# A change to a kernel

A Trainium2 kernel in Tile. Each change is traced through the code before it is run; then its result is given, and at the end why.

## The inputs

From the reference program:

~~~python
D_MODEL = 1024
BATCH = 1
SEQ = 512
DEPTH = 2
HEAD_DIM = 64
SB_HEADS = D_MODEL // (4 * HEAD_DIM)
SWA_HEADS = D_MODEL // (2 * HEAD_DIM)
SWA_KV_HEADS = SWA_HEADS // 4
ML_HEADS = D_MODEL // (4 * HEAD_DIM)
SB_WIDTH = SB_HEADS * HEAD_DIM
SWA_WIDTH = SWA_HEADS * HEAD_DIM
SWA_KV_WIDTH = SWA_KV_HEADS * HEAD_DIM
ML_WIDTH = ML_HEADS * HEAD_DIM
MIX_WIDTH = SB_WIDTH + SWA_WIDTH + ML_WIDTH
IN_SPLITS = (SB_WIDTH, SB_WIDTH, SB_WIDTH, SWA_WIDTH, SWA_KV_WIDTH, SWA_KV_WIDTH,
             2 * ML_WIDTH, ML_WIDTH, ML_HEADS, ML_HEADS, ML_WIDTH)
N_IN = sum(IN_SPLITS)
BLOCK = 128
WINDOW = 128
ML_CHUNK = 128
CONV_WIDTH = 4
NUM_BUCKETS = 32
MAX_DISTANCE = 128
MEM_TOKENS = 256
XATTN_HEADS = 4
XATTN_HEAD_DIM = D_MODEL // XATTN_HEADS
D_FF = ((8 * D_MODEL // 3 + 255) // 256) * 256
ALPHA = (2 * DEPTH) ** 0.25
BETA = (8 * DEPTH) ** -0.25
LN_EPS = 1e-5
kernel_name = "hybrid_sb_swa_mlstm_macaron_deepnorm"
_drawn_inputs = setup_inputs
def setup_inputs(seed: int = 0) -> dict:
    key = jax.random.key(seed)
    ks = jax.random.split(key, 22)
    f32 = jnp.float32
    def dense(k, shape, fan_in, scale=1.0):
        return jax.random.normal(k, shape, f32) * (scale * fan_in ** -0.5)
    return {
        "x": jax.random.normal(ks[0], (BATCH, SEQ, D_MODEL), f32),
        "mem": jax.random.normal(ks[1], (BATCH, MEM_TOKENS, D_MODEL), f32),
        "ffn1_w_in": dense(ks[2], (DEPTH, D_MODEL, 2 * D_FF), D_MODEL),
        "ffn1_w_out": dense(ks[3], (DEPTH, D_FF, D_MODEL), D_FF, BETA),
        "mix_w_in": dense(ks[4], (DEPTH, D_MODEL, N_IN), D_MODEL),
        "ml_conv_w": dense(ks[5], (DEPTH, CONV_WIDTH, 2 * ML_WIDTH), CONV_WIDTH),
        "ml_conv_b": 0.01 * jax.random.normal(ks[6], (DEPTH, 2 * ML_WIDTH), f32),
        "ml_i_bias": 0.1 * jax.random.normal(ks[7], (DEPTH, ML_HEADS), f32),
        "ml_f_bias": jnp.linspace(3.0, 6.0, ML_HEADS, dtype=f32)[None, :]
                     + 0.1 * jax.random.normal(ks[8], (DEPTH, ML_HEADS), f32),
        "ml_norm_g": 1.0 + 0.01 * jax.random.normal(ks[9], (DEPTH, ML_WIDTH), f32),
        "swa_sinks": 0.5 * jax.random.normal(ks[10], (DEPTH, SWA_HEADS), f32),
        "rel_bias": 0.1 * jax.random.normal(ks[11], (NUM_BUCKETS, SWA_HEADS), f32),
        "mix_w_out": dense(ks[12], (DEPTH, MIX_WIDTH, D_MODEL), MIX_WIDTH, BETA),
        "xattn_w_q": dense(ks[13], (DEPTH, D_MODEL, D_MODEL), D_MODEL),
        "xattn_w_kv": dense(ks[14], (DEPTH, D_MODEL, 2 * D_MODEL), D_MODEL),
        "xattn_w_o": dense(ks[15], (DEPTH, D_MODEL, D_MODEL), D_MODEL, BETA),
        "ffn2_w_in": dense(ks[16], (DEPTH, D_MODEL, 2 * D_FF), D_MODEL),
        "ffn2_w_out": dense(ks[17], (DEPTH, D_FF, D_MODEL), D_FF, BETA),
        "ln_g": 1.0 + 0.01 * jax.random.normal(ks[18], (DEPTH, 4, D_MODEL), f32),
        "ln_b": 0.01 * jax.random.normal(ks[19], (DEPTH, 4, D_MODEL), f32),
    }
def setup_inputs(seed=0):
    import zlib
    import numpy as np
    out = dict(_drawn_inputs(seed))
    spreads = {}
    factors = {'ml_conv_b': 8.0, 'ml_i_bias': 8.0, 'ml_norm_g': 8.0, 'swa_sinks': 8.0, 'rel_bias': 8.0}
    for name, (base, spread) in spreads.items():
        noise = np.random.default_rng([zlib.crc32(name.encode()), seed]).standard_normal(out[name].shape)
        drawn = base * np.exp(spread * noise) if base else spread * noise
        out[name] = __import__('jax').numpy.asarray(drawn.astype(out[name].dtype))
    for name, factor in factors.items():
        out[name] = (out[name] * factor).astype(out[name].dtype)
    return out
~~~

## The kernel

This version passes the check below. Parts that the changes do not touch are left out, as marked.

~~~python
import math
from contextlib import ExitStack
import concourse.bass as bass
import concourse.tile as tile
from concourse import mybir
F32 = mybir.dt.float32
F32R = mybir.dt.float32r
AF = mybir.ActivationFunctionType
ALU = mybir.AluOpType
P = 128
S = 512
D = 1024
KT = D // P
NT = S // P
DFF = 2816
FT = DFF // P
DEPTH = 2
MEM = 256
MT = MEM // P
SWH = 8
MLH = 4
SCR = 10
M2K = 44
NB = 32
ALPHA = (2 * DEPTH) ** 0.25
LN_EPS = 1e-5
class Thread:
    def __init__(self, gen, banks):
        self.gen, self.banks, self.ready, self.on = gen, banks, 0.0, False
class Net:
    def __init__(self, ctx, tc, A, out):
        self.ctx, self.tc, self.nc, self.A, self.out = ctx, tc, tc.nc, A, out
        nc = tc.nc
        self.const = ctx.enter_context(tc.tile_pool(name="const", bufs=1))
        self.per = ctx.enter_context(tc.tile_pool(name="per", bufs=1))
        self.wp = ctx.enter_context(tc.tile_pool(name="wp", bufs=1))
        self.sm = ctx.enter_context(tc.tile_pool(name="sm", bufs=1))
        self.ps = ctx.enter_context(tc.tile_pool(name="ps", bufs=8, space=bass.MemoryType.PSUM))
        self.uid = 0
        self.now = 0.0
        self.threads = []
        self.tbanks = 0
        self.x_nat = self.per.tile([P, NT, D], F32, name="x_nat")
        c = self.const
        self.ident = c.tile([P, P], F32, name="ident")
        nc.gpsimd.memset(self.ident, 0.0)
        nc.gpsimd.affine_select(out=self.ident, in_=self.ident, compare_op=ALU.not_equal, fill=1.0,
                                base=0, pattern=[[-1, P]], channel_multiplier=1)
        self.mhalf = c.tile([P, 1], F32, name="mhalf")
        nc.gpsimd.memset(self.mhalf, -0.5)
    def nm(self, s):
        self.uid += 1
        return f"{s}_{self.uid}"
    def bank(self, dt=F32):
        return self.ps.tile([P, 512], dt, tag="ps", name=self.nm("ps"))
    def scr(self, shape=(P, S)):
        return self.sm.tile(list(shape), F32, tag="scr", name=self.nm("scr"), bufs=SCR)
    def m2k(self, name, shape=(P, S), dt=F32):
        return self.mx.tile(list(shape), dt, tag="m2k", name=self.nm(name), bufs=M2K)
    def new_xT(self):
        self.xTH = self.per.tile([P, KT, S], F32R, tag="xT", name=self.nm("xTH"), bufs=2)
        self.xTL = self.per.tile([P, KT, S], F32R, tag="xT", name=self.nm("xTL"), bufs=2)
    def mm(self, out, l, r, start, stop, **k):
        n = out.free_size()
        self.now += max(n / 2.4, 107) / 1e3 if l.dtype == F32R else max(4 * n / 2.4, 215) / 1e3
        self.nc.tensor.matmul(out, l, r, start=start, stop=stop, **k)
    def tp(self, out, i, ident=None):
        self.now += 0.107
        self.nc.tensor.transpose(out, i, self.ident if ident is None else ident)
    def mm3(self, out, lH, lL, rH, rL, start, stop, **k):
        self.mm(out, lH, rH, start, False, **k)
        self.mm(out, lH, rL, False, False, **k)
        self.mm(out, lL, rH, False, stop, **k)
    def spawn(self, gen, banks):
        self.threads.append(Thread(gen, banks))
# ... lines 76 to 90 left out
    def step(self, t):
        try:
            lat = next(t.gen)
            t.ready = self.now + lat
        except StopIteration:
            self.threads.remove(t)
    def drain(self, upto=0):
        while len(self.threads) > upto:
            self.tick()
            on = [t for t in self.threads if t.on]
            if on and len(self.threads) > upto:
                self.now = max(self.now, min(t.ready for t in on))
    def weight(self, pieces, shape, share=False):
        nc = self.nc
        raw = self.wp.tile([P] + shape, F32, tag="raw", name=self.nm("raw"), bufs=4)
        for sl, src in pieces:
            nc.sync.dma_start(raw[sl], src)
        H = self.wp.tile([P] + shape, F32R, tag="wH", name=self.nm("wH"), bufs=4)
        L = self.wp.tile([P] + shape, F32R, tag="wL", name=self.nm("wL"), bufs=4)
        nc.scalar.copy(H, raw)
        if share:
            k = shape[0] // 2
            nc.vector.tensor_sub(L[:, :k], raw[:, :k], H[:, :k].bitcast(F32))
            nc.gpsimd.tensor_sub(L[:, k:], raw[:, k:], H[:, k:].bitcast(F32))
        else:
            nc.vector.tensor_sub(L, raw, H.bitcast(F32))
        return H, L
    def w_cols(self, w, c0, n=P, share=False):
        return self.weight([((slice(None),), w[:, c0:c0 + n].rearrange("(k p) n -> p k n", p=P))], [KT, n], share)
    def w_rows(self, w, k0, nk, c0, n=512):
        return self.weight([((slice(None),), w[k0 * P:(k0 + nk) * P, c0:c0 + n]
                             .rearrange("(k p) n -> p k n", p=P))], [nk, n])
    def proj_T(self, out, W, t0, t1, src=None):
        H, L = W
        xH, xL = src or (self.xTH, self.xTL)
        for k in range(KT):
            self.mm3(out[:, t0:t1], H[:, k], L[:, k], xH[:, k, t0:t1], xL[:, k, t0:t1], k == 0, k == KT - 1)
            if k % 2:
                self.tick()
    def split(self, H, L, src):
        self.nc.scalar.copy(H, src)
        self.nc.vector.tensor_sub(L, src, H.bitcast(F32))
    def transpose_x(self, t):
        for h in range(2):
            b = self.bank()
            for k in range(4):
                kk = 4 * h + k
                self.tp(b[:, k * P:(k + 1) * P], self.x_nat[:, t, kk * P:(kk + 1) * P])
            bb = b.rearrange("p (k n) -> p k n", k=4)
            sl = (slice(None), slice(4 * h, 4 * h + 4), slice(t * P, (t + 1) * P))
            self.split(self.xTH[sl], self.xTL[sl], bb)
    def ln_load(self, l, i):
        gb = []
        for h in range(2):
            for n in ("ln_g", "ln_b"):
                w = self.scr()
                self.nc.sync.dma_start(w, self.A[n][l, i:i + 1, h * 512:(h + 1) * 512].broadcast_to([P, 512]))
                gb.append(w)
        return gb
    def ln_half(self, t, c, y, scale, st):
        nc = self.nc
        xs = self.x_nat[:, t, c * 512:(c + 1) * 512]
        nc.vector.scalar_tensor_tensor(xs, y, scale, xs, ALU.mult, ALU.add)
        nc.vector.bn_stats(st[:, c, :], xs)
    def ln_norm(self, t, st, gb):
        nc = self.nc
        mv = self.sm.tile([P, 2], F32, tag="mv", name=self.nm("mv"), bufs=3)
        nc.vector.bn_aggr(mv, st)
        ve = self.sm.tile([P, 1], F32, tag="ve", name=self.nm("ve"), bufs=3)
        nc.vector.tensor_scalar_add(ve, mv[:, 1:2], LN_EPS / ALPHA ** 2)
        rs = self.sm.tile([P, 1], F32, tag="rs", name=self.nm("rs"), bufs=3)
# ... lines 162 to 167 left out
    def out_proj(self, hH, hL, wsrc, scale, l, lni, nxt, tail=4, drain_at=0):
        nk = len(hH)
        sts = [self.sm.tile([P, 2, 6], F32, tag="st", name=self.nm("st"), bufs=5) for _ in range(NT)]
        gr = [(k, min(2, nk - k)) for k in range(0, nk, 2)]
        gb = None
        for c in range(2):
            banks = [self.bank() for _ in range(NT)]
            ntail = tail if c == 1 else 0
            def mms(t, k0, n, W):
                for k in range(n):
                    kk = k0 + k
                    ts = slice(t * P, (t + 1) * P)
                    self.mm3(banks[t], hH[kk][:, ts], hL[kk][:, ts], W[0][:, k], W[1][:, k],
                             kk == 0, kk == nk - 1)
            for gi, (k0, n) in enumerate(gr[:len(gr) - ntail]):
                if c == 0 and gi == drain_at:
                    self.drain()
                W = wsrc(k0, n, c)
                for t in range(NT):
                    mms(t, k0, n, W)
                    self.tick()
            if c == 0:
                gb = self.ln_load(l, lni)
                for t in range(NT):
                    self.ln_half(t, 0, banks[t], scale, sts[t])
        Ws = [(k0, n, wsrc(k0, n, 1)) for k0, n in gr[len(gr) - tail:]]
        if nxt is not None:
            self.new_xT()
        for t in range(NT):
            for gi, (k0, n, W) in enumerate(Ws):
                if gi == tail - 1 and t >= 2 and nxt is not None:
                    self.transpose_x(t - 2)
                mms(t, k0, n, W)
            self.ln_half(t, 1, banks[t], scale, sts[t])
            self.ln_norm(t, sts[t], gb)
            if nxt is None:
                for h in range(2):
                    hs = slice(h * 512, (h + 1) * 512)
                    self.nc.sync.dma_start(self.out[t * P:(t + 1) * P, hs], self.x_nat[:, t, hs])
        if nxt is not None:
            self.enter(nxt)
    def enter(self, nxt):
        for i, _ in enumerate(nxt.early()):
            if i < 2:
                self.transpose_x(2 + i)
        nxt.early_done = True
    def load_x(self, nxt):
        nc = self.nc
        for t in range(NT):
            if t == 2 and isinstance(nxt, Ffn):
                nxt.prefetch()
            nc.sync.dma_start(self.x_nat[:, t, :], self.A["x"][0, t * P:(t + 1) * P, :])
        self.new_xT()
        self.transpose_x(0)
        self.transpose_x(1)
        self.enter(nxt)
    def run(self, stages=None):
# ... lines 225 to 229 left out
        A = self.A
# ... lines 231 to 240 left out
    def swa_bias(self):
        nc, A, c = self.nc, self.A, self.const
        self.biasT = c.tile([P, SWH, 2 * P], F32, name="biasT")
        with self.tc.tile_pool(name="biasp", bufs=1) as bp, \
                self.tc.tile_pool(name="biasd", bufs=1, space=bass.MemoryType.DRAM) as dp:
            hot = bp.tile([NB, P], F32, name="hot")
            nc.sync.dma_start(hot, A["bucket_hot"])
            rb = bp.tile([NB, SWH], F32, name="rb")
            nc.sync.dma_start(rb, A["rel_bias"])
            lb = bp.tile([NB, SWH, P], F32, name="lb")
            nc.vector.tensor_copy(lb, rb[:, :, None].broadcast_to([NB, SWH, P]))
            for h in range(SWH):
                b = self.bank()
                nc.tensor.matmul(b[:, :P], lb[:, h], hot, start=True, stop=True)
                F = bp.tile([P, 383], F32, tag="F", name=self.nm("F"), bufs=3)
                nc.gpsimd.memset(F, -1e30)
                nc.vector.tensor_copy(F[:, P:2 * P], b[:, :P])
                d = dp.tile([P * 383], F32, tag="biasD", name=self.nm("biasD"), bufs=SWH)
# ... lines 259 to 261 left out
    def mixer_consts(self):
        nc, A, c = self.nc, self.A, self.const
        f = c.tile([P, P], F32, name="tri_f")
        nc.gpsimd.memset(f, -1.0)
        self.nones = c.tile([P, P], F32R, name="nones")
# ... lines 267 to 269 left out
        self.ntri = c.tile([P, P], F32R, name="ntri")
        nc.vector.tensor_copy(self.ntri, f)
        self.selp = c.tile([MLH, 2, P], F32, name="selp")
        nc.vector.tensor_copy(self.selp.rearrange("h p (a n) -> h (p a) n", a=2),
                              self.ident[:MLH, :4, None].broadcast_to([MLH, 4, 64]))
        self.chunk1 = c.tile([MLH, S], F32, name="chunk1")
# ... lines 276 to 278 left out
        for l in range(DEPTH):
# ... lines 280 to 285 left out
            cwT = c.tile([P, 4, 8], F32, name=self.nm("cwT"))
            nc.vector.tensor_copy(cwT[:, :, :5], b[:, :32].rearrange("p (j n) -> p j n", n=8)[:, :, :5])
            ib = c.tile([MLH, 1], F32, name=self.nm("ib"))
            fb = c.tile([MLH, 1], F32, name=self.nm("fb"))
            nc.sync.dma_start(ib, A["ml_i_bias"][l].rearrange("(h o) -> h o", o=1))
            nc.sync.dma_start(fb, A["ml_f_bias"][l].rearrange("(h o) -> h o", o=1))
            sk = c.tile([P, SWH], F32, name=self.nm("sk"))
            nc.sync.dma_start(sk, A["swa_sinks"][l:l + 1].broadcast_to([P, SWH]))
            self.mix_small.append((cwT, ib, fb, sk))
class Ffn:
    def __init__(self, net, l, w_in, w_out, lni):
        self.net, self.l, self.w_in, self.w_out, self.lni = net, l, w_in, w_out, lni
    def pair(self, f):
        n = self.net
        return (n.w_cols(self.w_in, f * P), n.bank()), (n.w_cols(self.w_in, DFF + f * P), n.bank())
    def prefetch(self):
        self.W0 = self.net.w_cols(self.w_in, 0, share=True)
    def early(self):
        n = self.net
        self.first = []
        for f in range(2):
            for part in range(2):
                W = getattr(self, "W0", None) if f + part == 0 else None
                W, b = W or n.w_cols(self.w_in, part * DFF + f * P, share=True), n.bank()
                n.proj_T(b, W, 0, 256)
                self.first.append((W, b))
                yield
    def body(self, nxt):
        n, nc = self.net, self.net.nc
        with n.tc.tile_pool(name=n.nm("ffn"), bufs=1) as fp:
            hH = fp.tile([P, FT, S], F32R, name=n.nm("hH"))
            hL = fp.tile([P, FT, S], F32R, name=n.nm("hL"))
            def act(f, pa, pb):
                s = n.scr()
                nc.scalar.activation(s, pa, AF.Silu)
                nc.vector.tensor_mul(s, s, pb)
                n.split(hH[:, f], hL[:, f], s)
            for f in range(FT):
                bs = []
                for part in range(2):
                    if f < 2:
                        W, b = self.first[2 * f + part]
                        n.proj_T(b, W, 256, 512)
                    else:
                        W, b = n.w_cols(self.w_in, part * DFF + f * P), n.bank()
# ... lines 331 to 333 left out
            n.out_proj([hH[:, f] for f in range(FT)], [hL[:, f] for f in range(FT)],
                       lambda k0, k, c: n.w_rows(self.w_out, k0, k, c * 512), 0.5 / ALPHA, self.l, self.lni, nxt)
class Mixer:
    def __init__(self, net, l):
        self.net, self.l = net, l
        self.w_in, self.w_out = net.A["mix_w_in"][l], net.A["mix_w_out"][l]
    def early(self):
        n = self.net
        self.first = []
        for j in range(4):
            W, b = n.w_cols(self.w_in, 1536 + j * P, share=True), n.bank()
            n.proj_T(b, W, 0, 256)
            self.first.append((W, b))
            yield
    def body(self, nxt):
        n, nc, w_in = self.net, self.net.nc, self.w_in
        l = self.l
        n.mx_ctx = ExitStack()
        n.mx = n.mx_ctx.enter_context(n.tc.tile_pool(name=n.nm("mx"), bufs=1))
        self.cwT, self.ib, self.fb, self.sk = n.mix_small[l]
        m2k = n.m2k
# ... lines 355 to 364 left out
        self.gn = n.sm.tile([P, NT, 8], F32, tag="gn", name=n.nm("gn"), bufs=1)
        def ev1(t, b):
            nc.scalar.copy(self.gn[:, t], b[:, 384:392])
            nc.vector.tensor_copy(self.vx[t // 2][:, t % 2, :, 0:64], b[:, 128:384].rearrange("p (h n) -> p h n", n=64))
            nc.scalar.copy(self.v_sw[:, t], b[:, 0:128])
# ... lines 370 to 375 left out
        self.ySB = [[m2k("ySB", dt=F32R) for _ in range(2)] for _ in range(2)]
        self.yML = [[m2k("yML", dt=F32R) for _ in range(2)] for _ in range(2)]
        n.spawn(self.mlstm(), 3)
        def ev2(t, b):
            nc.vector.tensor_copy(self.v_sb[t // 2][:, t % 2], b[:, 0:256])
            e = n.scr([P, 256])
            nc.scalar.activation(e, b[:, 256:512], AF.Exp, scale=-1.0)
            nc.scalar.activation(e, e, AF.Ln, bias=1.0)
            nc.scalar.activation(e, e, AF.Exp, scale=-1.0)
            nc.gpsimd.tensor_mul(self.og[t // 2][:, t % 2], e, self.ng)
# ... lines 386 to 388 left out
        for p in range(2):
            for dst, c0, sc, parts in ((self.q_sb, 0, 0.125, "HL"), (self.k_sb, 256, 1.0, "HH")):
                W, b = n.w_cols(w_in, c0 + p * P), n.bank()
                n.proj_T(b, W, 0, S)
                dst.append(self.stack(b, sc, parts))
            for h in (2 * p, 2 * p + 1):
                n.spawn(self.sb_head(h), 3)
        W, b = n.w_cols(w_in, 1280), n.bank()
# ... lines 397 to 399 left out
        for i in range(4):
            W = n.weight([((slice(None), slice(None), slice(64 * a, 64 * a + 64)),
                           w_in[:, 768 + 64 * (i + 4 * a):832 + 64 * (i + 4 * a)]
                           .rearrange("(k p) n -> p k n", p=P)) for a in range(2)], [KT, P])
            b = n.bank()
            n.proj_T(b, W, 0, S)
            self.q_sw.append(self.stack(b, 0.125, "HL"))
        self.ySW = [[m2k("ySW", dt=F32R) for _ in range(4)] for _ in range(2)]
        for nn in range(NT):
            for g in range(2):
# ... lines 410 to 413 left out
        def wsrc(k0, nk, c):
            cs = slice(c * 512, (c + 1) * 512)
            if k0 < 4:
                return n.w_rows(self.w_out, 0 if k0 == 0 else 6, 2, c * 512)
            i = k0 - 4
            return n.weight([((slice(64 * a, 64 * a + 64),),
                              self.w_out[256 + 256 * a + 64 * i:384 + 256 * a + 64 * i, cs]
                              .rearrange("(k p) n -> p k n", p=64)) for a in range(2)], [2, 512])
        n.drain(8)
        n.out_proj(ys[0], ys[1], wsrc, 1.0 / ALPHA, l, 1, nxt, drain_at=2)
        if not isinstance(nxt, Xattn):
            n.mx_ctx.close()
    def stack(self, b, scale, parts):
        n, nc = self.net, self.net.nc
        out = [n.m2k("st", dt=F32R) for _ in range(2)]
        rest = n.m2k("stL", dt=F32R) if parts == "HH" else None
        for a in range(2):
            own, other = slice(64 * a, 64 * a + 64), slice(64 - 64 * a, 128 - 64 * a)
            t = out[a]
            nc.scalar.mul(t[own], b[own], scale)
            nc.vector.scalar_tensor_tensor(t[other] if rest is None else rest[own], b[own], scale,
                                           t[own].bitcast(F32), ALU.mult, ALU.subtract)
            if rest is not None:
                nc.gpsimd.tensor_copy(t[other], t[own].bitcast(F32))
        return out + ([] if rest is None else [rest])
    def conv(self, j, b):
        n, nc, cwT = self.net, self.net.nc, self.cwT
        acc = n.scr([P, S])
        nc.scalar.activation(acc, b, AF.Identity, bias=cwT[:, j, 4:5], scale=cwT[:, j, 3:4])
        for tap in (2, 1, 0):
            d = 3 - tap
            nc.vector.scalar_tensor_tensor(acc[:, d:], b[:, :S - d], cwT[:, j, tap:tap + 1], acc[:, d:], ALU.mult,
                                           ALU.add)
        q = n.m2k("qkml")
        nc.scalar.activation(q, acc, AF.Silu)
        if j >= 2:
            nc.gpsimd.tensor_scalar_mul(q, q, 0.125)
        return q
    def natural(self, pieces, width, evac):
        n, w_in = self.net, self.w_in
        bs = [n.bank() for _ in range(NT)]
        for k0 in range(0, KT, 2):
            ps, o = [], 0
            for c0, w in pieces:
                ps.append(((slice(None), slice(None), slice(o, o + w)),
                           w_in[k0 * P:(k0 + 2) * P, c0:c0 + w].rearrange("(k p) n -> p k n", p=P)))
                o += w
            H, L = n.weight(ps, [2, width])
            for t in range(NT):
                ts = slice(t * P, (t + 1) * P)
                for k in range(2):
                    kk = k0 + k
                    n.mm3(bs[t][:, :width], n.xTH[:, kk, ts], n.xTL[:, kk, ts], H[:, k], L[:, k],
                          kk == 0, kk == KT - 1)
# ... lines 468 to 470 left out
    def sb_head(self, h):
# ... lines 472 to 478 left out
        def front(j):
            q0 = j * P
            W = S - q0
            z[j] = n.bank()
            n.mm(z[j][:, :W], kHH[:, q0:q0 + P], qT[:, q0:], True, False)
            n.mm(z[j][:, :W], kL[r, q0:q0 + P], qT[r, q0:], False, True)
            a = n.scr([P, W])
            nc.scalar.activation(a, z[j][:, :W], AF.Abs)
            nc.scalar.activation(a, a, AF.Exp, scale=-1.0)
            nc.scalar.activation(a, a, AF.Ln, bias=1.0)
            nc.vector.scalar_tensor_tensor(a, z[j][:, :W], 0.0, a, ALU.max, ALU.add)
            nc.gpsimd.affine_select(out=a[:, :P], in_=a[:, :P], compare_op=ALU.is_gt, fill=0.0, base=0,
                                    pattern=[[1, P]], channel_multiplier=-1)
            o = 256 if j == 3 else 0
            H, L = sH[min(j, 2)][:, o:o + W], sL[min(j, 2)][:, o:o + W]
            nc.vector.tensor_copy(H, a)
            nc.vector.tensor_sub(L, a, H.bitcast(F32))
            sp[j] = (H, L)
        def back(j):
            W = S - j * P
            acc = dict(skip_group_check=True)
            for i in range(3, j, -1):
                off = (i - j) * P
                n.mm(z[j][:, off:W], self.net.nones, sp[i][0], False, False, **acc)
                n.mm(z[j][:, off:W], self.net.nones, sp[i][1], False, False, **acc)
            n.mm(z[j][:, :W], self.net.ntri, sp[j][0], False, False, **acc)
            n.mm(z[j][:, :W], self.net.ntri, sp[j][1], False, True, **acc)
            w = n.scr([P, W])
            nc.scalar.activation(w, z[j][:, :W], AF.Exp)
            nc.gpsimd.affine_select(out=w[:, :P], in_=w[:, :P], compare_op=ALU.is_gt, fill=0.0, base=0,
                                    pattern=[[1, P]], channel_multiplier=-1)
            return w
        o = n.bank()
        def av(j, w):
            n.mm(o[:, j * P:], self.v_sb[j // 2][:, j % 2, hp * P:(hp + 1) * P], w, j == 3, j == 0,
                 skip_group_check=True)
        yield 5.0
        front(3)
        front(2)
        yield 6.0
        w = back(3)
        front(1)
        yield 2.5
        av(3, w)
        w = back(2)
        front(0)
        yield 3.0
        av(2, w)
        yield 4.0
        w = back(1)
        yield 2.5
        av(1, w)
        w = back(0)
        yield 3.0
        av(0, w)
        n.split(self.ySB[0][hp][r], self.ySB[1][hp][r], o[r])
    def swa_unit(self, nn, g):
        n, nc, sk = self.net, self.net.nc, self.sk
        nb = 1 if nn == 0 else 2
        ns = slice(nn * P, (nn + 1) * P)
        W = nb * P
        kc = (nn - nb + 1) * P
        r = slice(64 * g, 64 * g + 64)
        def small(tag):
            return n.sm.tile([P, 4], F32, tag=tag, name=n.nm(tag), bufs=3)
        yield 3.0
        m = small("swm")
        lt = [n.scr([P, 2, 256]) for _ in range(2)]
        lg = [lt[i // 2][:, i % 2, :W] for i in range(4)]
        for i2 in range(2):
            b = n.bank()
            for i in (2 * i2, 2 * i2 + 1):
                o = (i % 2) * 256
                q = self.q_sw[i][g]
                n.mm(b[:, o:o + W], q[:, ns], self.k_sw[g][:, kc:kc + W], True, False)
                n.mm(b[:, o:o + W], q[r, ns], self.k_sw[2][r, kc:kc + W], False, True)
            for i in (2 * i2, 2 * i2 + 1):
                o = (i % 2) * 256
                nc.vector.tensor_tensor_reduce(lg[i], b[:, o:o + W], n.biasT[:, 4 * g + i, 2 * P - W:], 1.0,
                                               sk[:, 4 * g + i:4 * g + i + 1], ALU.add, ALU.max, m[:, i:i + 1])
        nm = small("swnm")
        nc.vector.tensor_scalar_mul(nm, m, -1.0)
        es = small("swes")
        nc.vector.tensor_sub(es, sk[:, 4 * g:4 * g + 4], m)
        nc.scalar.activation(es, es, AF.Exp)
        den = small("swden")
        for i in range(4):
            nc.scalar.activation(lg[i], lg[i], AF.Exp, bias=nm[:, i:i + 1], accum_out=den[:, i:i + 1])
        nc.vector.tensor_add(den, den, es)
        nc.vector.reciprocal(den, den)
        for i in range(4):
            nc.vector.tensor_scalar_mul(lg[i], lg[i], den[:, i:i + 1])
        yield 6.0
        ob = None
        pTs = []
        for blk in range(nb):
            b = n.bank()
            for i in range(4):
                n.tp(b[:, i * P:(i + 1) * P], lg[i][:, blk * P:(blk + 1) * P])
            pT = n.scr()
            nc.scalar.copy(pT, b)
            pTs.append(pT)
        yield 1.5
        ob = n.bank()
        for blk in range(nb):
            n.mm(ob, self.v_sw[:, nn - nb + 1 + blk], pTs[blk], blk == 0, blk == nb - 1)
        for i in range(4):
            n.split(self.ySW[0][i][r, ns], self.ySW[1][i][r, ns], ob[r, i * P:(i + 1) * P])
    def mlstm(self):
        n, nc = self.net, self.net.nc
        V, ACT, G = nc.vector, nc.scalar, nc.gpsimd
        qk, vx, gn = self.qk_ml, self.vx, self.gn
        R4 = [MLH, S]
        def row(name):
            return n.m2k(name, R4)
        def chunks(ap):
            return ap.rearrange("h (c n) -> h c n", c=NT)
        def end(ap):
            return chunks(ap)[:, :, P - 1:P]
        def small(tag, shape):
            return n.sm.tile(shape, F32, tag=tag, name=n.nm(tag), bufs=1)
# ... lines 600 to 611 left out
        nb = row("nb")
# ... lines 613 to 618 left out
        M = row("M")
# ... lines 620 to 654 left out
        Cb = [n.sm.tile([P, 2, 65], F32, tag="Cb", name=n.nm("Cb"), bufs=2) for _ in range(2)]
# ... lines 656 to 661 left out
        def scores(c):
# ... lines 663 to 666 left out
            E = n.m2k("E", [P, MLH, P])
# ... lines 668 to 677 left out
            for a in range(2):
                V.tensor_mul(Ep[:, a], Ep[:, a], sb[a][:, :2 * P].rearrange("p (h n) -> p h n", h=2))
            return E
        def keys(c):
            cs = slice(c * P, (c + 1) * P)
            kb = n.bank()
            wk = n.scr([P, MLH, 64])
            for p in range(2):
                n.tp(kb[:, p * P:(p + 1) * P], qk[2 + p][:, cs])
            V.tensor_tensor(wk, kb[:, :2 * P].rearrange("p (a n) -> p a n", a=MLH),
                            col[:, 1, c][:, :, None].broadcast_to([P, MLH, 64]), ALU.mult)
            return wk
        yield 2.0
        for c in range(NT):
            E = scores(c)
# ... lines 693 to 717 left out
            dn = n.sm.tile([P, MLH, 1], F32, tag="mldn", name=n.nm("mldn"), bufs=2)
# ... lines 719 to 740 left out
class Xattn:
    def __init__(self, net, l):
        self.net, self.l = net, l
        self.w_q, self.w_o = net.A["xattn_w_q"][l], net.A["xattn_w_o"][l]
    @staticmethod
    def memory(n, l):
        nc, w_kv = n.nc, n.A["xattn_w_kv"][l]
        mem = n.per.tile([P, 2, KT, MEM], F32R, tag="xT", name=n.nm("memT"), bufs=2)
        mH, mL = mem[:, 0], mem[:, 1]
        for m in range(MT):
            mn = n.wp.tile([P, D], F32, tag="raw", name=n.nm("mn"), bufs=4)
            nc.sync.dma_start(mn, n.A["mem"][0, m * P:(m + 1) * P, :])
            for h in range(2):
                b = n.bank()
                for k in range(4):
                    n.tp(b[:, k * P:(k + 1) * P], mn[:, (4 * h + k) * P:(4 * h + k + 1) * P])
                sl = (slice(None), slice(4 * h, 4 * h + 4), slice(m * P, (m + 1) * P))
                n.split(mH[sl], mL[sl], b.rearrange("p (k n) -> p k n", k=4))
        n.mk = [[n.m2k("kT", [P, 2, MEM], F32R) for _ in range(2)] for _ in range(4)]
        n.mv = [[[n.m2k("v", dt=F32R) for _ in range(2)] for _ in range(2)] for _ in range(MT)]
        for j in range(KT):
            W, b = n.w_cols(w_kv, j * P), n.bank()
            n.proj_T(b, W, 0, MEM, (mH, mL))
            n.split(*[k[:, j % 2] for k in n.mk[j // 2]], b[:, :MEM])
        for c in range(2):
            bs = [n.bank() for _ in range(MT)]
            for k0 in range(0, KT, 2):
                H, L = n.w_rows(w_kv, k0, 2, D + c * 512)
                for m in range(MT):
                    ms = slice(m * P, (m + 1) * P)
                    for k in range(2):
                        kk = k0 + k
# ... lines 773 to 776 left out
    def early(self):
        n = self.net
        self.first = []
        for j in range(4):
            W, b = n.w_cols(self.w_q, j * P, share=True), n.bank()
            n.proj_T(b, W, 0, 256)
            self.first.append((W, b))
            yield
    def body(self, nxt):
        n, nc, l = self.net, self.net.nc, self.l
        if not hasattr(n, "mk"):
            n.mx_ctx = ExitStack()
            n.mx = n.mx_ctx.enter_context(n.tc.tile_pool(name=n.nm("mx"), bufs=1))
# ... lines 790 to 792 left out
        for j in range(KT):
# ... lines 794 to 796 left out
            else:
                W, b = n.w_cols(self.w_q, j * P), n.bank()
                n.proj_T(b, W, 0, S)
            q = [n.m2k("qT", dt=F32R) for _ in range(2)]
            nc.scalar.mul(q[0], b, 1.0 / 16)
            nc.vector.scalar_tensor_tensor(q[1], b, 1.0 / 16, q[0].bitcast(F32), ALU.mult, ALU.subtract)
# ... lines 803 to 811 left out
        n.out_proj(self.o[0], self.o[1], lambda k0, k, c: n.w_rows(self.w_o, k0, k, c * 512), 1.0 / ALPHA, l, 2, nxt,
# ... lines 813 to 815 left out
    def head(self, h):
        n, nc = self.net, self.net.nc
        V, ACT = nc.vector, nc.scalar
        yield 1.5
        nm = n.sm.tile([P, NT], F32, tag="xnm", name=n.nm("xnm"), bufs=2)
        sm = n.sm.tile([P, NT], F32, tag="xsm", name=n.nm("xsm"), bufs=2)
        ps = []
        for u in range(2):
            b = n.bank()
            for i in range(2):
                ns = slice((2 * u + i) * P, (2 * u + i + 1) * P)
                for dt in range(2):
                    q, k = self.q[2 * h + dt], n.mk[h]
                    n.mm3(b[:, i * MEM:(i + 1) * MEM], q[0][:, ns], q[1][:, ns], k[0][:, dt], k[1][:, dt],
                          dt == 0, dt == 1)
            us = slice(2 * u, 2 * u + 2)
            V.tensor_reduce(nm[:, us], b.rearrange("p (i n) -> p i n", i=2), mybir.AxisListType.X, ALU.max, negate=True)
            p = n.scr([P, 2, MEM])
            for i in range(2):
                t = 2 * u + i
                ACT.activation(p[:, i], b[:, i * MEM:(i + 1) * MEM], AF.Exp, bias=nm[:, t:t + 1],
                               accum_out=sm[:, t:t + 1])
            V.reciprocal(sm[:, us], sm[:, us])
            for i in range(2):
                V.tensor_scalar_mul(p[:, i], p[:, i], sm[:, 2 * u + i:2 * u + i + 1])
            ps.append(p)
            yield 1.5 if u == 0 else 3.0
        pT = []
        for m in range(MT):
            b = n.bank()
            for t in range(NT):
                n.tp(b[:, t * P:(t + 1) * P], ps[t // 2][:, t % 2, m * P:(m + 1) * P])
            pT.append((n.m2k("pTH", dt=F32R), n.m2k("pTL", dt=F32R)))
            n.split(*pT[m], b)
        yield 2.5
        for dt in range(2):
            b = n.bank()
            c0 = (h % 2) * 256 + dt * P
            for m in range(MT):
                v = n.mv[m][h // 2]
                n.mm3(b, v[0][:, c0:c0 + P], v[1][:, c0:c0 + P], *pT[m], m == 0, m == MT - 1)
            o = [n.m2k("oT", dt=F32R) for _ in range(2)]
            n.split(*o, b)
            for i in range(2):
                self.o[i][2 * h + dt] = o[i]
_INS = ["x", "mem", "ffn1_w_in", "ffn1_w_out", "mix_w_in", "ml_conv_w", "ml_conv_b", "ml_i_bias",
        "ml_f_bias", "ml_norm_g", "swa_sinks", "rel_bias", "mix_w_out", "xattn_w_q", "xattn_w_kv",
        "xattn_w_o", "ffn2_w_in", "ffn2_w_out", "ln_g", "ln_b"]
def constants():
    import numpy as np
    dist = 127 - np.arange(P)
    d = np.maximum(dist, 1)
    half = NB // 2
    large = half + (np.log(d / half) / np.log(128 / half) * (NB - half)).astype(np.int32)
    bucket = np.where(dist < half, dist, np.minimum(large, NB - 1))
    hot = (np.arange(NB)[:, None] == bucket[None]).astype(np.float32)
    return {"bucket_hot": hot}
def build(tc, A, out, stages=None):
    with ExitStack() as ctx:
        Net(ctx, tc, A, out).run(stages)
def kernel(**inputs):
# ... lines 877 to 883 left out
    for name, a in [(n, inputs[n]) for n in _INS] + list(constants().items()):
        a = _np.ascontiguousarray(a)
        arrays[f"in_{name}_dram"] = a
        args[name] = nc.dram_tensor(f"in_{name}_dram", a.shape, _mybir.dt.from_np(a.dtype),
                                    kind="ExternalInput").ap()
    out = nc.dram_tensor("out_0_dram", (1, S, D), F32, kind="ExternalOutput").ap()
# ... lines 890 to 894 left out
~~~

## The check

Each version is built for the chip and then run in the instruction-level simulator with its race detector on. The run must end, and the outputs must be finite and agree with the reference within bounds. A version can fail by a data race, a semaphore race, a deadlock, NaN or inf, wrong values, a read of memory that it has not written, or a refusal by the build. The simulator fills memory that was never written with NaN and refuses most reads of bytes that still belong to an earlier tile. Tile gives a tile its slot at its first write; tiles of one tag take their slots in the order in which the code first writes them, while other ready work may be reordered; a deadlock over slots is found when the kernel is built. The race detector takes semaphore waits and drains, with what follows from them, as order. Queue order serves between TensorE's matmuls and transposes, except in the row-tile case below; on another engine it does not order a compute instruction's write after an earlier compute instruction's read, whatever the distance. It also counts as data races, when nothing orders them, two engines on one PSUM bank and 32-partition quadrant, reads included; two matmuls from different row tiles of one tiling mode into one bank and quadrant; and two Pool instructions in which different Q7 cores both read or both write the same 16 partitions, the cores being counted from each operand's start partition. A wait on an engine's compute instruction covers its earlier compute instructions. Most reads of SBUF or PSUM bytes last written under another tensor's name are refused, padding included.

## Change 1, to the kernel above

~~~diff
--- before.py
+++ after.py
@@ -19,8 +19,9 @@
 MT = MEM // P
 SWH = 8
 MLH = 4
-SCR = 10
+SCR = 6
 M2K = 44
+RAW = 3
 NB = 32
 ALPHA = (2 * DEPTH) ** 0.25
 LN_EPS = 1e-5
@@ -37,6 +38,7 @@
         self.sm = ctx.enter_context(tc.tile_pool(name="sm", bufs=1))
         self.ps = ctx.enter_context(tc.tile_pool(name="ps", bufs=8, space=bass.MemoryType.PSUM))
         self.uid = 0
+        self.raws = {}
         self.now = 0.0
         self.threads = []
         self.tbanks = 0
@@ -100,11 +102,16 @@
             on = [t for t in self.threads if t.on]
             if on and len(self.threads) > upto:
                 self.now = max(self.now, min(t.ready for t in on))
-    def weight(self, pieces, shape, share=False):
+    def raw(self, key, shape, pieces):
+        if key not in self.raws:
+            t = self.wp.tile([P] + shape, F32, tag="raw", name=self.nm("raw"), bufs=RAW)
+            for sl, src in pieces:
+                self.nc.sync.dma_start(t[sl], src)
+            self.raws = {k: v for k, v in self.raws.items() if k[0] == key[0]}
+            self.raws[key] = t
+        return self.raws[key]
+    def prep(self, raw, shape, share=False):
         nc = self.nc
-        raw = self.wp.tile([P] + shape, F32, tag="raw", name=self.nm("raw"), bufs=4)
-        for sl, src in pieces:
-            nc.sync.dma_start(raw[sl], src)
         H = self.wp.tile([P] + shape, F32R, tag="wH", name=self.nm("wH"), bufs=4)
         L = self.wp.tile([P] + shape, F32R, tag="wL", name=self.nm("wL"), bufs=4)
         nc.scalar.copy(H, raw)
@@ -115,11 +122,16 @@
         else:
             nc.vector.tensor_sub(L, raw, H.bitcast(F32))
         return H, L
-    def w_cols(self, w, c0, n=P, share=False):
-        return self.weight([((slice(None),), w[:, c0:c0 + n].rearrange("(k p) n -> p k n", p=P))], [KT, n], share)
-    def w_rows(self, w, k0, nk, c0, n=512):
-        return self.weight([((slice(None),), w[k0 * P:(k0 + nk) * P, c0:c0 + n]
-                             .rearrange("(k p) n -> p k n", p=P))], [nk, n])
+    def w_cols(self, name, w, c0, half=0, n=256, share=False):
+        b0 = c0 - half * P
+        raw = self.raw((name, "c", b0), [KT, n], [((slice(None),), w[:, b0:b0 + n].rearrange("(k p) n -> p k n", p=P))])
+        return self.prep(raw[:, :, half * P:half * P + P], [KT, P], share)
+    def w_rows(self, name, w, k0, nk, c0, top):
+        b0 = k0 - k0 % 4
+        nb = min(4, top - b0)
+        raw = self.raw((name, "r", b0, c0), [nb, 512],
+                       [((slice(None),), w[b0 * P:(b0 + nb) * P, c0:c0 + 512].rearrange("(k p) n -> p k n", p=P))])
+        return self.prep(raw[:, k0 - b0:k0 - b0 + nk], [nk, 512])
     def proj_T(self, out, W, t0, t1, src=None):
         H, L = W
         xH, xL = src or (self.xTH, self.xTL)
@@ -295,18 +307,22 @@
 class Ffn:
     def __init__(self, net, l, w_in, w_out, lni):
         self.net, self.l, self.w_in, self.w_out, self.lni = net, l, w_in, w_out, lni
-    def pair(self, f):
-        n = self.net
-        return (n.w_cols(self.w_in, f * P), n.bank()), (n.w_cols(self.w_in, DFF + f * P), n.bank())
+        self.tag = f"ffn{l}{lni}"
+        self.start = False
+    def cols(self, f, part, share=False):
+        if f < 2 and self.start:
+            return self.net.w_cols((self.tag, part), self.w_in, part * DFF + f * P, n=P, share=share)
+        return self.net.w_cols((self.tag, part), self.w_in, part * DFF + f * P, f % 2, share=share)
     def prefetch(self):
-        self.W0 = self.net.w_cols(self.w_in, 0, share=True)
+        self.start = True
+        self.W0 = self.cols(0, 0, True)
     def early(self):
         n = self.net
         self.first = []
         for f in range(2):
             for part in range(2):
                 W = getattr(self, "W0", None) if f + part == 0 else None
-                W, b = W or n.w_cols(self.w_in, part * DFF + f * P, share=True), n.bank()
+                W, b = W or self.cols(f, part, True), n.bank()
                 n.proj_T(b, W, 0, 256)
                 self.first.append((W, b))
                 yield
@@ -327,12 +343,12 @@
                         W, b = self.first[2 * f + part]
                         n.proj_T(b, W, 256, 512)
                     else:
-                        W, b = n.w_cols(self.w_in, part * DFF + f * P), n.bank()
+                        W, b = self.cols(f, part), n.bank()
                         n.proj_T(b, W, 0, S)
                     bs.append(b)
                 act(f, *bs)
             n.out_proj([hH[:, f] for f in range(FT)], [hL[:, f] for f in range(FT)],
-                       lambda k0, k, c: n.w_rows(self.w_out, k0, k, c * 512), 0.5 / ALPHA, self.l, self.lni, nxt)
+                       lambda k0, k, c: n.w_rows(self.tag, self.w_out, k0, k, c * 512, FT), 0.5 / ALPHA, self.l, self.lni, nxt)
 class Mixer:
     def __init__(self, net, l):
         self.net, self.l = net, l
@@ -341,7 +357,7 @@
         n = self.net
         self.first = []
         for j in range(4):
-            W, b = n.w_cols(self.w_in, 1536 + j * P, share=True), n.bank()
+            W, b = n.w_cols("ml", self.w_in, 1536 + j * P, j % 2, share=True), n.bank()
             n.proj_T(b, W, 0, 256)
             self.first.append((W, b))
             yield
@@ -378,7 +394,7 @@
         n.spawn(self.mlstm(), 3)
         def ev2(t, b):
             nc.vector.tensor_copy(self.v_sb[t // 2][:, t % 2], b[:, 0:256])
-            e = n.scr([P, 256])
+            e = n.m2k("e", [P, 256])
             nc.scalar.activation(e, b[:, 256:512], AF.Exp, scale=-1.0)
             nc.scalar.activation(e, e, AF.Ln, bias=1.0)
             nc.scalar.activation(e, e, AF.Exp, scale=-1.0)
@@ -388,19 +404,22 @@
         self.q_sb, self.k_sb = [], []
         for p in range(2):
             for dst, c0, sc, parts in ((self.q_sb, 0, 0.125, "HL"), (self.k_sb, 256, 1.0, "HH")):
-                W, b = n.w_cols(w_in, c0 + p * P), n.bank()
+                W, b = n.w_cols("sb", w_in, c0 + p * P, p), n.bank()
                 n.proj_T(b, W, 0, S)
                 dst.append(self.stack(b, sc, parts))
             for h in (2 * p, 2 * p + 1):
                 n.spawn(self.sb_head(h), 3)
-        W, b = n.w_cols(w_in, 1280), n.bank()
+        W, b = n.w_cols("ksw", w_in, 1280, n=P), n.bank()
         n.proj_T(b, W, 0, S)
         self.k_sw = self.stack(b, 1.0, "HH")
         self.q_sw = []
         for i in range(4):
-            W = n.weight([((slice(None), slice(None), slice(64 * a, 64 * a + 64)),
-                           w_in[:, 768 + 64 * (i + 4 * a):832 + 64 * (i + 4 * a)]
-                           .rearrange("(k p) n -> p k n", p=P)) for a in range(2)], [KT, P])
+            raw = n.raw(("qsw", i // 2), [KT, 2, P],
+                        [((slice(None), slice(None), a),
+                          w_in[:, 768 + 256 * a + P * (i // 2):896 + 256 * a + P * (i // 2)]
+                          .rearrange("(k p) n -> p k n", p=P)) for a in range(2)])
+            W = n.prep(raw[:, :, :, 64 * (i % 2):64 * (i % 2) + 64], [KT, 2, 64])
+            W = [t.rearrange("p k a n -> p k (a n)") for t in W]
             b = n.bank()
             n.proj_T(b, W, 0, S)
             self.q_sw.append(self.stack(b, 0.125, "HL"))
@@ -412,13 +431,15 @@
         n.tbanks = 4
         ys = [self.ySB[i] + self.yML[i] + self.ySW[i] for i in range(2)]
         def wsrc(k0, nk, c):
-            cs = slice(c * 512, (c + 1) * 512)
+            w = self.w_out[:, c * 512:(c + 1) * 512]
             if k0 < 4:
-                return n.w_rows(self.w_out, 0 if k0 == 0 else 6, 2, c * 512)
-            i = k0 - 4
-            return n.weight([((slice(64 * a, 64 * a + 64),),
-                              self.w_out[256 + 256 * a + 64 * i:384 + 256 * a + 64 * i, cs]
-                              .rearrange("(k p) n -> p k n", p=64)) for a in range(2)], [2, 512])
+                src = [((slice(None), slice(2 * a, 2 * a + 2)),
+                        w[768 * a:768 * a + 256].rearrange("(k p) n -> p k n", p=P)) for a in range(2)]
+            else:
+                src = [((slice(64 * a, 64 * a + 64),),
+                        w[256 + 256 * a:512 + 256 * a].rearrange("(k p) n -> p k n", p=64)) for a in range(2)]
+            raw = n.raw(("mo", c, k0 // 4), [4, 512], src)
+            return n.prep(raw[:, k0 % 4:k0 % 4 + 2], [2, 512])
         n.drain(8)
         n.out_proj(ys[0], ys[1], wsrc, 1.0 / ALPHA, l, 1, nxt, drain_at=2)
         if not isinstance(nxt, Xattn):
@@ -438,7 +459,7 @@
         return out + ([] if rest is None else [rest])
     def conv(self, j, b):
         n, nc, cwT = self.net, self.net.nc, self.cwT
-        acc = n.scr([P, S])
+        acc = n.m2k("acc")
         nc.scalar.activation(acc, b, AF.Identity, bias=cwT[:, j, 4:5], scale=cwT[:, j, 3:4])
         for tap in (2, 1, 0):
             d = 3 - tap
@@ -456,9 +477,10 @@
             ps, o = [], 0
             for c0, w in pieces:
                 ps.append(((slice(None), slice(None), slice(o, o + w)),
-                           w_in[k0 * P:(k0 + 2) * P, c0:c0 + w].rearrange("(k p) n -> p k n", p=P)))
+                           w_in[k0 // 4 * 512:k0 // 4 * 512 + 512, c0:c0 + w].rearrange("(k p) n -> p k n", p=P)))
                 o += w
-            H, L = n.weight(ps, [2, width])
+            raw = n.raw(("nat", width, k0 // 4), [4, width], ps)
+            H, L = n.prep(raw[:, k0 % 4:k0 % 4 + 2], [2, width])
             for t in range(NT):
                 ts = slice(t * P, (t + 1) * P)
                 for k in range(2):
@@ -482,7 +504,7 @@
             z[j] = n.bank()
             n.mm(z[j][:, :W], kHH[:, q0:q0 + P], qT[:, q0:], True, False)
             n.mm(z[j][:, :W], kL[r, q0:q0 + P], qT[r, q0:], False, True)
-            a = n.scr([P, W])
+            a = n.m2k("sc", [P, W])
             nc.scalar.activation(a, z[j][:, :W], AF.Abs)
             nc.scalar.activation(a, a, AF.Exp, scale=-1.0)
             nc.scalar.activation(a, a, AF.Ln, bias=1.0)
@@ -503,7 +525,7 @@
                 n.mm(z[j][:, off:W], self.net.nones, sp[i][1], False, False, **acc)
             n.mm(z[j][:, :W], self.net.ntri, sp[j][0], False, False, **acc)
             n.mm(z[j][:, :W], self.net.ntri, sp[j][1], False, True, **acc)
-            w = n.scr([P, W])
+            w = n.m2k("sc", [P, W])
             nc.scalar.activation(w, z[j][:, :W], AF.Exp)
             nc.gpsimd.affine_select(out=w[:, :P], in_=w[:, :P], compare_op=ALU.is_gt, fill=0.0, base=0,
                                     pattern=[[1, P]], channel_multiplier=-1)
@@ -512,7 +534,7 @@
         def av(j, w):
             n.mm(o[:, j * P:], self.v_sb[j // 2][:, j % 2, hp * P:(hp + 1) * P], w, j == 3, j == 0,
                  skip_group_check=True)
-        yield 5.0
+        yield 6.5
         front(3)
         front(2)
         yield 6.0
@@ -543,7 +565,7 @@
             return n.sm.tile([P, 4], F32, tag=tag, name=n.nm(tag), bufs=3)
         yield 3.0
         m = small("swm")
-        lt = [n.scr([P, 2, 256]) for _ in range(2)]
+        lt = [n.m2k("lg", [P, 2, 256]) for _ in range(2)]
         lg = [lt[i // 2][:, i % 2, :W] for i in range(4)]
         for i2 in range(2):
             b = n.bank()
@@ -568,14 +590,14 @@
         nc.vector.reciprocal(den, den)
         for i in range(4):
             nc.vector.tensor_scalar_mul(lg[i], lg[i], den[:, i:i + 1])
-        yield 6.0
+        yield 9.0
         ob = None
         pTs = []
         for blk in range(nb):
             b = n.bank()
             for i in range(4):
                 n.tp(b[:, i * P:(i + 1) * P], lg[i][:, blk * P:(blk + 1) * P])
-            pT = n.scr()
+            pT = n.m2k("pT")
             nc.scalar.copy(pT, b)
             pTs.append(pT)
         yield 1.5
@@ -681,7 +703,7 @@
         def keys(c):
             cs = slice(c * P, (c + 1) * P)
             kb = n.bank()
-            wk = n.scr([P, MLH, 64])
+            wk = n.m2k("wk", [P, MLH, 64])
             for p in range(2):
                 n.tp(kb[:, p * P:(p + 1) * P], qk[2 + p][:, cs])
             V.tensor_tensor(wk, kb[:, :2 * P].rearrange("p (a n) -> p a n", a=MLH),
@@ -748,8 +770,7 @@
         mem = n.per.tile([P, 2, KT, MEM], F32R, tag="xT", name=n.nm("memT"), bufs=2)
         mH, mL = mem[:, 0], mem[:, 1]
         for m in range(MT):
-            mn = n.wp.tile([P, D], F32, tag="raw", name=n.nm("mn"), bufs=4)
-            nc.sync.dma_start(mn, n.A["mem"][0, m * P:(m + 1) * P, :])
+            mn = n.raw(("mem", l), [MT, D], [((slice(None),), n.A["mem"][0].rearrange("(m p) d -> p m d", p=P))])[:, m]
             for h in range(2):
                 b = n.bank()
                 for k in range(4):
@@ -759,13 +780,13 @@
         n.mk = [[n.m2k("kT", [P, 2, MEM], F32R) for _ in range(2)] for _ in range(4)]
         n.mv = [[[n.m2k("v", dt=F32R) for _ in range(2)] for _ in range(2)] for _ in range(MT)]
         for j in range(KT):
-            W, b = n.w_cols(w_kv, j * P), n.bank()
+            W, b = n.w_cols("kv", w_kv, j * P, j % 2), n.bank()
             n.proj_T(b, W, 0, MEM, (mH, mL))
             n.split(*[k[:, j % 2] for k in n.mk[j // 2]], b[:, :MEM])
         for c in range(2):
             bs = [n.bank() for _ in range(MT)]
             for k0 in range(0, KT, 2):
-                H, L = n.w_rows(w_kv, k0, 2, D + c * 512)
+                H, L = n.w_rows("kv", w_kv, k0, 2, D + c * 512, KT)
                 for m in range(MT):
                     ms = slice(m * P, (m + 1) * P)
                     for k in range(2):
@@ -778,7 +799,7 @@
         n = self.net
         self.first = []
         for j in range(4):
-            W, b = n.w_cols(self.w_q, j * P, share=True), n.bank()
+            W, b = n.w_cols("q", self.w_q, j * P, j % 2, share=True), n.bank()
             n.proj_T(b, W, 0, 256)
             self.first.append((W, b))
             yield
@@ -795,7 +816,7 @@
                 W, b = self.first[j]
                 n.proj_T(b, W, 256, 512)
             else:
-                W, b = n.w_cols(self.w_q, j * P), n.bank()
+                W, b = n.w_cols("q", self.w_q, j * P, j % 2), n.bank()
                 n.proj_T(b, W, 0, S)
             q = [n.m2k("qT", dt=F32R) for _ in range(2)]
             nc.scalar.mul(q[0], b, 1.0 / 16)
@@ -809,7 +830,7 @@
                 n.spawn(self.head(j // 2), 2)
         n.tbanks = 4
         n.drain(2)
-        n.out_proj(self.o[0], self.o[1], lambda k0, k, c: n.w_rows(self.w_o, k0, k, c * 512), 1.0 / ALPHA, l, 2, nxt,
+        n.out_proj(self.o[0], self.o[1], lambda k0, k, c: n.w_rows("xo", self.w_o, k0, k, c * 512, KT), 1.0 / ALPHA, l, 2, nxt,
                    drain_at=2)
         n.mx_ctx.close()
         del n.mk
@@ -830,7 +851,7 @@
                           dt == 0, dt == 1)
             us = slice(2 * u, 2 * u + 2)
             V.tensor_reduce(nm[:, us], b.rearrange("p (i n) -> p i n", i=2), mybir.AxisListType.X, ALU.max, negate=True)
-            p = n.scr([P, 2, MEM])
+            p = n.m2k("p", [P, 2, MEM])
             for i in range(2):
                 t = 2 * u + i
                 ACT.activation(p[:, i], b[:, i * MEM:(i + 1) * MEM], AF.Exp, bias=nm[:, t:t + 1],
~~~

### Trace

**Step 1, the diff in order.**
- `SCR` 10→6, `RAW = 3`: slots of tags `scr` and `raw`.
- `self.raws`, `raw`, `prep`: one raw tile now serves two preparations. A new key drops every entry with another `k[0]`.
- `w_cols`, `w_rows`: raw blocks of 256 columns or four row tiles.
- `Ffn`: `pair` goes, `cols` and `self.start` come.
- `Mixer`: early columns, `sb`, `ksw`, `qsw`, `mo` and `nat` go through `raw`.
- Moved from `scr` to `m2k`: `e`, `acc`, both `sc`, `lg`, `pT`, `wk`, `p`. `M2K` stays 44.
- Two yields change: 5.0→6.5 and 6.0→9.0.
- `Xattn`: `mem`, `kv`, `q` and `xo` go through `raw`.

**Step 2, space.** A raw slot grows from 4 KiB to 8·256·4 = 8192 B. Three take 24576 B against 16384, so +8192. `scr` loses 4·2048 = 8192. The net is zero. The new `m2k` shapes are at most [P, 512] F32, 2048 B, so that slot does not grow for them.

**Step 3, can a key hit a stale raw tile?** `sb`: p=0 inserts b0=0 and b0=256. At p=1, c0=128 with half 1 gives b0=0, and 384 gives 256: two hits, two live tiles, three slots, with no load between. `ml`: 1536, hit, 1792, hit. `nat`: the widths 392 (gates end at `b[:, 384:392]`) and 512 separate the two calls.

Between layers other names are inserted (`nat`, `sb`, `mo`, `xo`), and `self.raws = {k: v ... if k[0] == key[0]}` removes the old ones. `ffn{l}{lni}` is unique. An FFN's two parts have different `k[0]`, so part 1 evicts part 0 and f=3 loads again: slow, but right.

FFN tail: nk=22, the tail is k0=14,16,18,20. k0=14 hits b0=12, just loaded for k0=12; b0=20 has nb=2. Every hit is to one of the last two raws.

**Step 4, indices and operands.** `qsw`: old column 768+64(i+4a); new 768+256a+128(i//2)+64(i%2). For i=3, a=1 both give 1216. Merging `(a n)` keeps 128 columns.

`mo`: for k0=2 the raw indices 2:4 hold rows 768:1024, old row tile 6. For k0=6 the indices 2:4 hold 256+256a+128 onward, the old i=2. `mem`: index m holds rows m·128 onward.

The sliced `prep` operands have at most three free dims in SBUF, and the Pool subtraction still sees SBUF only. Each raw tile is fully written by its DMAs before `nc.scalar.copy(H, raw)`.

**Step 5, does `SCR = 6` suffice?** `ln_load` holds four tiles from the middle of an output projection to its last `ln_norm`. The drain comes in c == 0 before it, so threads are gone by then. `act` needs one tile at a time. Uses in left-out lines cannot be counted.

**Step 6, does tag `m2k` still fit in 44 slots?** Eight kinds of tile moved there and no slot was added. Xattn alone: `mk` 4·2 = 8, `mv` 2·2·2 = 8, `q` 8·2 = 16, so 32. A head adds `p` (2) and `pT` (4) while its four q tiles come free, and its `oT` (4) after that. Two heads at once stay around 36 to 38. That place closes.

**Step 7, the end of the Mixer.** Where does `memory` run? Its call is left out, but printed lines narrow it. `memT` takes tag `xT`, `bufs=2`, both held by `xTH` and `xTL` until the last `q_sw` projection. The next `new_xT` comes in the tail of `out_proj`, with the early projections behind it. `if not hasattr(n, "mk")` and the pool left open for an `Xattn` successor show that `mk` is normally made in the Mixer's pool. The gap just after the `swa_unit` loop is the fitting place: before `n.drain(8)`, with units still outstanding.

**Step 8, count the live `m2k` tiles there.** Thirteen threads exist: mlstm, four heads, eight units. `n.drain(8)` permits eight to remain, and `drain_at=2` finishes them inside `out_proj`. Suppose heads and mlstm are done and unit (0,0) has ended:
- `mk` 8 + `mv` 8, read only in Xattn: 16.
- `ySB` 4, `yML` 4, read in both passes c of `out_proj`: 8.
- `ySW` 2·4 = 8. Unit (0,0) writes into all eight (`for i in range(4)`, both halves), so all hold slots.
- `q_sw`: `stack(..., "HL")` returns 2, four times: 8. Units up to (3,0) and (3,1) read them.
- `k_sw`: "HH" returns 3.

That is 43. `v_sw`, one [P, 4, 128] tile of 2 KiB, very likely makes 44; its allocation is left out. This equals `M2K`, so before the change the tag was just full, with `lg` and `pT` in `scr`.

**Step 9, the next unit, (1,0).** It now asks for `lt = [n.m2k("lg", [P, 2, 256]) for _ in range(2)]`. With 44 held, the first `tensor_tensor_reduce` into `lg[0]` has no slot. With 43, `lt[0]` gets one and `lt[1]` does not; `lt[0]` is freed only by its transposes, which need `nm`, and so the columns of `m` that the writes to `lt[1]` also produce.

Can any holder be freed first? `q_sw` and `k_sw` wait for later units. `ySW` waits for `out_proj` to read columns that these units write. `ySB` and `yML` wait for pass c=1, which the code writes after the drain. `mk` and `mv` wait for Xattn. All stand behind the blocked write, and first writes of one tag keep code order. The cycle closes, and the build finds it.

**Step 10, could the units be over before the kv tiles are written?** Threads advance through `tick`, whose body is left out. The four heads each wait about 26 µs by their yields, and the unit's middle yield grew to 9.0. `n.drain(8)` and `drain_at=2` show that units are expected to outlast the drain. Earlier peaks (heads with their split tiles, `sc`, `wk`, the mlstm rows) tighten the same tag.

**Step 11, weighing.** The raw cache, indices, operands and total space hold. The fault likely met first is slot exhaustion of `m2k` when a sliding-window unit asks for `lg` beside 16 kv tiles, 16 outputs and 11 or 12 operands. It rests on the inferred place of `memory`. Tile adds the waits, so no race is expected. The forecast is a deadlock over slots found at build.

Verdict before the run: it deadlocks (chance of passing: 27 in 100).

### Result

The version deadlocked.

~~~text
DeadlockException: Deadlock detected!
Tile scr_983_6262 (needed by I-6263, InstDMACopy from kernel.py::159) is waiting for a slot of tag 'scr' of pool 'sm' (bufs=6); all of that tag's slots are held by scr_807_5190, scr_808_5192, scr_809_5194, scr_810_5196, scr_981_6258, scr_982_6260.
Tile wH_816_5213 (needed by I-5215, InstTensorCopy from kernel.py::117) is waiting for a slot of tag 'wH' of pool 'wp' (bufs=4); all of that tag's slots are held by wH_761_4898, wH_772_4965, wH_803_5134, wH_805_5162.
Tile pT_749_4874 (needed by I-4875, InstTensorCopy from kernel.py::601) is waiting for a slot of tag 'm2k' of pool 'mx_356' (bufs=44); all of that tag's slots are held by kT_594_4044, kT_595_4045, kT_596_4046, kT_597_4047, kT_598_4048, kT_599_4049, kT_600_4050, kT_601_4051, lg_733_4798, lg_734_4799, lg_741_4831, lg_742_4832, stL_529_3700, st_527_3698, st_528_3699, st_541_3781, st_542_3782, st_553_3860, st_554_3861, st_568_3930, st_569_3931, st_578_3999, st_579_4000, v_602_4052, v_603_4053, v_606_4056, v_607_4057, vsw_367_2874, yML_392_3020, yML_393_3021, yML_394_3022, yML_395_3023, ySB_388_301 [cut]
Tile raw_854_5496 (needed by I-5497, InstDMACopy from kernel.py::109) is waiting for a slot of tag 'raw' of pool 'wp' (bufs=3); all of that tag's slots are held by raw_815_5210, raw_820_5221, raw_843_5406.
If the tiles on a line above must be live at the same time, raise bufs= for their tag or give some of them another tag.
  line 911, in kernel: with _tile.TileContext(nc) as tc:
~~~

## Trying a fix

Steps 8 and 9 found it. The message's `m2k` line counts 8 `kT`, 4 `v`, 11 `st`/`stL`, `vsw`, 4 `lg` and 16 outputs (partly cut): 44, and `pT_749` waits. Four `v` remain unwritten. Both tags must leave `m2k`; `scr` has 6.

~~~diff
--- before.py
+++ after.py
@@ -566,5 +566,5 @@
         yield 3.0
         m = small("swm")
-        lt = [n.m2k("lg", [P, 2, 256]) for _ in range(2)]
+        lt = [n.scr([P, 2, 256]) for _ in range(2)]
         lg = [lt[i // 2][:, i % 2, :W] for i in range(4)]
         for i2 in range(2):
@@ -593,12 +593,11 @@
         yield 9.0
         ob = None
-        pTs = []
+        pbs = [n.bank() for _ in range(nb)]
         for blk in range(nb):
-            b = n.bank()
             for i in range(4):
-                n.tp(b[:, i * P:(i + 1) * P], lg[i][:, blk * P:(blk + 1) * P])
-            pT = n.m2k("pT")
+                n.tp(pbs[blk][:, i * P:(i + 1) * P], lg[i][:, blk * P:(blk + 1) * P])
+        pTs = [t.rearrange("p a n -> p (a n)") for t in lt[:nb]]
+        for pT, b in zip(pTs, pbs):
             nc.scalar.copy(pT, b)
-            pTs.append(pT)
         yield 1.5
         ob = n.bank()
~~~

Without `lg` and `pT`, `m2k` holds 40 tiles there and 44 once the last four `v` are written. Each unit takes two `scr` slots and writes its transposes back into them after both blocks are read, so three units fit in 6. Space is unchanged. A unit now holds two banks for a moment; likely at most seven are live. The risk is more than three units at once in left-out scheduling, or a later peak that this fault hid. Chance of passing: 77 in 100.

The patched version passed the check.

The run confirms that freeing `m2k` of `lg` and `pT` ends the deadlock; nothing was run on a chip. The patch cures the fault, but takes back the move of `lg`. The copy into `lt[0]` now waits for block 1's transposes too. "Both tags must leave" is false: both are tile names under tag `m2k`, and more slots would also add capacity, if space allows. How many units and banks are live at once rests on left-out lines. The hunks were not run separately.

## Why change 1 failed

The rule is in the message: a tile waits while every slot of its tag is held. A unit's `lg` tiles come free only after its last transposes. The other holders wait for later units, `out_proj` or Xattn. Before the change, `lg` and `pT` lay in `scr` with ten slots, outside `m2k`.

On a chip. The build stops while the instructions are being ordered, so no program exists and nothing reaches a chip.

The trace in hindsight. The forecast was right. Steps 8 and 9 decided it. Step 8's "`mk` 8 + `mv` 8" is false for the stop: only four v tiles are held, so the list without `lg` is 40. Step 9's "the first `tensor_tensor_reduce` into `lg[0]` has no slot" is false: four `lg` tiles got slots, and the first unit tile refused was `pT_749`. Step 11's "asks for `lg` beside 16 kv tiles" repeats both errors. Step 10's "about 26 µs" is false: 6.5+6.0+2.5+3.0+4.0+2.5+3.0 = 27.5. Steps 7 and 10 rested on left-out lines; the holders now show kv tiles beside unfinished units, and one vsw slot. The `scr` count that step 5 left open is no separate fault: the patched version passes with six slots, though it puts `lg` back among them. The message's `scr`, `wH` and `raw` lines name later instructions than `pT_749`'s, and the patched version passes with those slot counts unchanged.

To carry over. When tiles move into a shared tag, count that tag's holders against its `bufs` where stages overlap, including the next tile a unit needs while it and other units still hold their earlier ones.
